# A change to a kernel

A Trainium2 kernel in raw Bass. Each change is traced through the code before it is run; then its result is given, and at the end why.

## The inputs

From the reference program:

~~~python
D_MODEL = 1024
BATCH = 1
SEQ = 512
DEPTH = 1
DEC_BATCH = 8
DEC_SEQ = 4
PAST_LEN = 4096
PAGE_SIZE = 128
MIX_WIDTH = D_MODEL
ATTN_WIDTH = D_MODEL // 2
POOL_WIDTH = MIX_WIDTH - ATTN_WIDTH
HEAD_DIM = 64
N_HEADS = ATTN_WIDTH // HEAD_DIM
IN_WIDTH = 3 * ATTN_WIDTH + POOL_WIDTH
POOL_WINDOWS = (2, 4, 8, 16)
N_POOL_GROUPS = len(POOL_WINDOWS)
POOL_GROUP = POOL_WIDTH // N_POOL_GROUPS
POOL_STATE = max(POOL_WINDOWS) - 1
MOBA_BLOCK = 256
MOBA_TOPK = 3
N_BUCKETS = 32
MAX_DISTANCE = 128
D_FF = 4 * D_MODEL
N_MOD = 6
QCHUNK = 64
EPS = 1e-6
NEG = -1e30
SCALE = HEAD_DIM ** -0.5
kernel_name = 'hymba_moba_pool_adaln_decode_step'
_drawn_inputs = setup_inputs
def setup_inputs(seed: int = 0) -> dict:
    key = jax.random.key(seed)
    ks = jax.random.split(key, 24)
    n_pages = PAST_LEN // PAGE_SIZE
    n_phys = (DEC_BATCH * n_pages * 5) // 4
    f32 = jnp.float32
    def nrm(k, shape, s):
        return jax.random.normal(k, shape, f32) * s
    page_table = jax.random.permutation(ks[5], n_phys)[:DEC_BATCH * n_pages]
    page_table = page_table.reshape(DEC_BATCH, n_pages).astype(jnp.int32)
    return {
        'x_prompt': nrm(ks[0], (BATCH, SEQ, D_MODEL), 1.0),
        'x_sample': nrm(ks[1], (DEC_BATCH, DEC_SEQ, D_MODEL), 1.0),
        'cache_k': nrm(ks[2], (DEPTH, n_phys, PAGE_SIZE, N_HEADS, HEAD_DIM), 1.0),
        'cache_v': nrm(ks[3], (DEPTH, n_phys, PAGE_SIZE, N_HEADS, HEAD_DIM), 1.0),
        'state_pool': nrm(ks[4], (DEPTH, DEC_BATCH, POOL_STATE, POOL_WIDTH), 1.0),
        'page_table': page_table,
        'c_prompt': nrm(ks[6], (BATCH, D_MODEL), 1.0),
        'c_sample': nrm(ks[7], (DEC_BATCH, D_MODEL), 1.0),
        'w_ada': nrm(ks[8], (DEPTH, D_MODEL, N_MOD * D_MODEL), 0.02),
        'b_ada': nrm(ks[9], (DEPTH, N_MOD * D_MODEL), 0.01),
        'norm_mix': 1.0 + nrm(ks[10], (DEPTH, D_MODEL), 0.1),
        'w_in': nrm(ks[11], (DEPTH, D_MODEL, IN_WIDTH), D_MODEL ** -0.5),
        'rel_bias': nrm(ks[12], (N_BUCKETS, N_HEADS), 0.5),
        'w_pool': nrm(ks[13], (DEPTH, N_POOL_GROUPS, POOL_GROUP, POOL_GROUP), POOL_GROUP ** -0.5),
        'pool_scale': 1.0 + nrm(ks[14], (DEPTH, POOL_WIDTH), 0.1),
        'w_out': nrm(ks[15], (DEPTH, MIX_WIDTH, D_MODEL), MIX_WIDTH ** -0.5),
        'norm_mlp': 1.0 + nrm(ks[16], (DEPTH, D_MODEL), 0.1),
        'w_up': nrm(ks[17], (DEPTH, D_MODEL, D_FF), D_MODEL ** -0.5),
        'w_down': nrm(ks[18], (DEPTH, D_FF, D_MODEL), D_FF ** -0.5),
        'norm_final': 1.0 + nrm(ks[19], (D_MODEL,), 0.1),
    }
def setup_inputs(seed=0):
    import zlib
    import numpy as np
    out = dict(_drawn_inputs(seed))
    spreads = {}
    factors = {'cache_k': 3.096, 'cache_v': 2.968, 'b_ada': 3.197, 'rel_bias': 2.906}
    for name, (base, spread) in spreads.items():
        noise = np.random.default_rng([zlib.crc32(name.encode()), seed]).standard_normal(out[name].shape)
        drawn = base * np.exp(spread * noise) if base else spread * noise
        out[name] = __import__('jax').numpy.asarray(drawn.astype(out[name].dtype))
    for name, factor in factors.items():
        out[name] = (out[name] * factor).astype(out[name].dtype)
    return out
~~~

## The kernel

This version passes the check below. Parts that the changes do not touch are left out, as marked.

~~~python
import math
from contextlib import ExitStack
import numpy as np
import concourse.bass as bass
from concourse import mybir
F32 = mybir.dt.float32
F32R = mybir.dt.float32r
I32 = mybir.dt.int32
ALU = mybir.AluOpType
ACT = mybir.ActivationFunctionType
AX = mybir.AxisListType
P = 128
D = 1024
FT = D // P
S = 512
TT = S // P
DB, DT = 8, 4
NS = DB * DT
NH, HD = 8, 64
AW = NH * HD
HP = AW // P
NG = 4
WINDOWS = (2, 4, 8, 16)
STATE = 15
FF = 4096
PAGE = 128
PAGES = 32
N_PHYS = 320
BLOCKS = 16
PPB = 2
TOPK = 3
HT = NH * DT
NMOD = 6 * FT
SH1, SC1, G1, SH2, SC2, G2 = (i * FT for i in range(6))
EPS = 1e-6
NEG = -1e30
SCALE = HD ** -0.5
PIECE = 512
SLOTS = 4
VEC_MIX, VEC_MLP, VEC_POOL, VECS = NMOD, NMOD + FT, NMOD + 2 * FT, NMOD + 2 * FT + NG
REV = 2 * P + P - 1
# ... lines 42 to 47 left out
QUADS = P // HT
UNITS = PAGES // QUADS
# ... lines 50 to 56 left out
def bucket(n):
    n = max(n, 0)
    if n < 16:
        return n
    return min(16 + int(math.log(n / 16) / math.log(8) * 16), 31)
def shape_constants():
# ... lines 63 to 79 left out
    for i in range(REV):
        rel = 2 * P - 1 - i
        if rel >= 0:
            c32[bucket(rel), o + i] = 1.0
        else:
            cmask[:, i] = NEG
    c32[31, C32["far"][0]:C32["far"][1]] = 1.0
# ... lines 87 to 101 left out
def decoder_step(nc, x_prompt, x_sample, cache_k, cache_v, state_pool, page_table, c_prompt, c_sample, w_ada, b_ada,
# ... lines 103 to 106 left out
    with ctx:
        def sb(name, shape, dt=F32):
            return ctx.enter_context(nc.sbuf_tensor(name, shape, dt))
        def sem(name):
            return ctx.enter_context(nc.semaphore(name))
        def shared(suffix, dt, stack):
            sizes = (("hT", [P, FT, S]), ("gT", [P, HP, S]), ("kT", [P, HP, S]), ("rwT", [P, 2 * FT * S]),
                     ("W", [P, 4, 4096]), ("mixT", [P, FT, S]))
            return [stack.enter_context(nc.sbuf_tensor(name + suffix, shape, dt)) for name, shape in sizes]
# ... lines 116 to 122 left out
        def const(name):
            return cst[:, C128[name][0]:C128[name][1]]
# ... lines 125 to 133 left out
        ring = rw[:, 0:FT * S].rearrange("p (s g n) -> p s g n", s=SLOTS, g=PPB)
# ... lines 135 to 142 left out
        QBD = sb("QBD", [P, DB, HP, HT])
# ... lines 144 to 182 left out
        LB = 3
# ... lines 184 to 197 left out
        relrows = rw[0:32, 6144:6144 + 6 * P].rearrange("p (s r) -> p s r", s=6)
        ada_sums = [rw[:, 7168:7168 + PIECE], rstd[:, :]]
        qT = gT
        v_tok = rw[:, 0:2048].rearrange("p (t n) -> p t n", t=TT)
# ... lines 202 to 204 left out
        UP = S + 16
# ... lines 206 to 213 left out
        PS = ctx.enter_context(nc.psum_tensor("PS", [P, 8, 512], F32))
        def bank(i, parts=P, n=512, off=0):
            return PS[0:parts, i, off:off + n]
        def sems(names):
            return [sem(n) for n in names.split()]
# ... lines 219 to 221 left out
        up_landed = [sem(f"up_landed{i}") for i in range(4)]
        tail_landed = [sem(f"tail_landed{i}") for i in range(6)]
        kv_landed = [sem(f"kv_landed{i}") for i in range(SLOTS)]
        bias_out, bias_back, row_out, outs, y_out = sems("bias_out bias_back row_out outs y_out")
# ... lines 226 to 248 left out
        up_high, up_low, dn_high, dn_low = sems("up_high up_low dn_high dn_low")
        so_ps, so_ev, ssq, sms_ps, sroot, h2s_ready = sems("so_ps so_ev ssq sms_ps sroot h2s_ready")
        so_copied, so_fold, sup_copied, sup_fold, sdn_copied, sdn_fold = sems(
            "so_copied so_fold sup_copied sup_fold sdn_copied sdn_fold")
        sup_ps, srelu, ssqr, sdn_ps, xs_done = sems("sup_ps srelu ssqr sdn_ps xs_done")
        fin_ps, fin_ss, fin_root, fin_y = sems("fin_ps fin_ss fin_root fin_y")
        scratch = nc.dram_tensor("bias_scratch", [NH, REV], F32, kind="Internal").ap()
        block = ctx.enter_context(nc.Block())
        wada = w_ada.rearrange("l (k p) n -> (l p) k n", p=P)
        win_d = w_in.rearrange("l (k p) n -> (l p) k n", p=P)
        wout_d = w_out.rearrange("l (k p) n -> (l p) k n", p=P)
        wup_d = w_up.rearrange("l (k p) n -> (l p) k n", p=P)
        wdown_d = w_down.rearrange("l (c k p) n -> (l c) p k n", p=P, k=PIECE // P)
        ck = cache_k.rearrange("l n p h d -> (l n) p (h d)")
        cv = cache_v.rearrange("l n p h d -> (l n) p (h d)")
# ... lines 264 to 269 left out
        PRE_SLOT = [0, 1, 2, 3, 0, 2, 0, 2] + [1, 0, 3, 2] * 2 + [1, 0]
        N_PRE = 18
        UP_SLOT, DOWN_SLOT = 2, 3
        UP_HIGH, DOWN_HIGH = 0, 1
        PARTS = 4
        PRE_USES = PRE_SLOT.count(DOWN_SLOT)
        N_CH = FF // PIECE
        def pre_piece(n):
            if n < 4:
                return wada[:, :, n * PIECE:(n + 1) * PIECE]
            if n < 8:
                return win_d[:, :, (n - 4) * PIECE:(n - 3) * PIECE]
            if n < 16:
                return wada[:, :, (n - 4) * PIECE:(n - 3) * PIECE]
            return wout_d[:, :, (n - 16) * PIECE:(n - 15) * PIECE]
        def wslot(s, cols=PIECE):
            return W[:, s, :].rearrange("p (k n) -> p k n", n=cols)
        def pre_landed(n):
            return w_landed[PRE_SLOT[n]], 16 * PRE_SLOT[:n + 1].count(PRE_SLOT[n])
        LAST = DB - 1
        def k_seq(b, j):
            return 2 * BLOCKS * b - BLOCKS + j
        def v_seq(b, j, more):
            return 2 * BLOCKS * b + (2 * BLOCKS if more else BLOCKS) + j
        ROUNDS = BLOCKS // SLOTS
        def k_landed(b, j):
            return 16 * PPB * (ROUNDS * (2 * b - 1) + j // SLOTS + 1)
        def v_landed(b, j, more):
            return 16 * PPB * (ROUNDS * (2 * b + (2 if more else 1)) + j // SLOTS + 1)
        tail_slots = [mixT[:, :, :].rearrange("p a b -> p (a b)"), W[:, UP_HIGH, :], W[:, UP_SLOT, :],
                      hT[:, :, :].rearrange("p a b -> p (a b)"), W[:, DOWN_HIGH, :], W[:, DOWN_SLOT, :]]
        TAIL_SLOTS = len(tail_slots)
        N_TAIL = 2 + 2 * N_CH
        def tail_slot(n, cols=PIECE):
            return tail_slots[n % TAIL_SLOTS].rearrange("p (k n) -> p k n", n=cols)
        def part(slot, q, memory=W):
            if slot in (UP_SLOT, UP_HIGH):
                return memory[:, slot, :].rearrange("p (k n) -> p k n", n=PIECE)[:, :, q * P:(q + 1) * P]
            return memory[:, slot, 1024 * q:1024 * q + 1024]
        def rows_part(slot, q, memory=W):
            return memory[:, slot, 1024 * q:1024 * q + 1024]
        def split_slot(s, cols=PIECE):
            return W_split[:, s, :].rearrange("p (k n) -> p k n", n=cols)
        ROWS = TT + 3
        FD, FP = 5, 6
        FC = 14
        UP_PASSES = HP * FT * 3
        LATE_UP = 40
        UP_PAGES = 30
        WIN_STEPS = 2 * sum(range(1, NG + 1)) + NG * 5
        @block.sync
        def _(sp):
            sp.dma_start(c_tok[0:1, :], c_prompt).then_inc(c_in, 16)
            sp.dma_start(c_tok[1:1 + DB, :], c_sample).then_inc(c_in, 16)
            sp.dma_start(cst[:, :], c128).then_inc(cst_in, 16)
            sp.dma_start(x_tok, x_prompt.rearrange("b (t p) d -> p (b t) d", p=P)).then_inc(x_in, 16)
# ... lines 326 to 348 left out
            def load_block(cache, b, j, seq):
                slot = j % SLOTS
                _, phys = nc.values_load_multi_w_load_instructions(pages[0:1, bass.ds(b * PAGES + PPB * j, PPB)],
                                                                   engines=[mybir.EngineType.SP])
                if not (isinstance(seq, int) and seq < SLOTS):
                    sp.wait_ge(kv_used, seq - SLOTS + 1)
                for pg in range(PPB):
                    sp.dma_start(ring[:, slot, pg, :], cache[bass.ds(phys[pg], 1), :, :].rearrange("a p n -> (a p) n"))\
                      .then_inc(kv_landed[slot], 16)
            def load_up(b, m):
                sp.dma_start(wslot(UP_SLOT)[:, :, m * P:(m + 1) * P], wup_d[:, :, bass.ds(b * PIECE + m * P, P)])\
                  .then_inc(up_landed[m], 16)
            def load_down(b):
                sp.dma_start(wslot(DOWN_SLOT, D), wdown_d[bass.ds(b, 1), :, :, :]
                             .rearrange("a p k n -> (a p) k n")).then_inc(w_landed[DOWN_SLOT], 16)
            sp.wait_ge(ada_part, 12)
# ... lines 365 to 367 left out
            sp.wait_ge(outs, 16 * 3)
            for j in range(BLOCKS):
                load_block(ck, 0, j, j)
            with sp.Fori(0, LAST) as b:
                for j in range(BLOCKS):
                    load_block(ck, b + 1, j, k_seq(b + 1, j))
                    if j == SLOTS:
                        load_down(b)
                    if j in (8, 12, 15):
                        m = (8, 12, 15).index(j)
                        sp.wait_ge(up_ps, HP * b + m + 1)
                        load_up(b + 1, m)
                for j in range(BLOCKS):
                    load_block(cv, b, j, v_seq(b, j, True))
                    if j == 2:
                        sp.wait_ge(up_ps, HP * (b + 1))
                        load_up(b + 1, HP - 1)
            sp.dma_start(nfb, bass.AP(norm_final.tensor, 0, [[0, P], [1, D]])).then_inc(nf_in, 16)
            def load_tail(n):
                i = n // 2 - 1
                if n < 2:
                    sp.dma_start(tail_slot(n), wout_d[:, :, n * PIECE:(n + 1) * PIECE]).then_inc(tail_landed[n % TAIL_SLOTS], 16)
                elif n % 2 == 0:
                    sp.dma_start(tail_slot(n), wup_d[:, :, i * PIECE:(i + 1) * PIECE]).then_inc(tail_landed[n % TAIL_SLOTS], 16)
                else:
                    sp.dma_start(tail_slot(n, D), wdown_d[i, :, :, :]).then_inc(tail_landed[n % TAIL_SLOTS], 16)
            for j in range(BLOCKS):
                load_block(cv, LAST, j, v_seq(LAST, j, False))
                if j == SLOTS - 1:
                    sp.wait_ge(dn_ps, FT * LAST)
                    load_down(LAST)
                    sp.wait_ge(qk, UNITS * DB)
                    load_tail(0)
            sp.wait_ge(up_ps, HP * DB)
            for n in (1, 2, 3):
                load_tail(n)
            sp.wait_ge(dn_ps, FT * DB)
            for n in range(4, N_TAIL):
                if n in (TAIL_SLOTS, TAIL_SLOTS + 1):
                    sp.wait_ge(so_ps, 1)
                elif n > TAIL_SLOTS + 1:
                    sp.wait_ge((sup_ps, sdn_ps)[n % 2], (n - TAIL_SLOTS) // 2)
                load_tail(n)
            for t in range(TT):
                sp.wait_ge(fin_y, t + 1)
                sp.dma_start(ypd[t, :, :], ybuf[t]).then_inc(y_out, 16)
            sp.wait_ge(fin_y, TT + 1)
            sp.dma_start(ysd, ybuf[TT][0:NS, :]).then_inc(y_out, 16)
            sp.wait_ge(bias_out, 16)
            sp.wait_ge(row_out, 16 * ROWS)
            sp.wait_ge(outs, 16 * 3)
            sp.wait_ge(y_out, 16 * (TT + 1))
        @block.gpsimd
        def _(pool):
            pool.memset(QBD[:, :, :, :], 0.0).then_inc(qbd_zero, 1)
            pool.dma_start(pool_sample[0, :, 0:STATE - DT, :], state_pool[0, :, DT:STATE, :]).then_inc(outs, 16)
            step = [0]
            def chain(ins):
                step[0] += 1
                ins.then_inc(win_step, 1)
                pool.wait_ge(win_step, step[0])
            def stream_low(high, high_done, ready):
                for f in range(FT):
                    pool.wait_ge(high_done, f + 1)
                    pool.tensor_tensor(h_lo[:, f, :], hT[:, f, :], high[:, f, :], ALU.subtract).then_inc(ready, 1)
# ... lines 433 to 451 left out
            L = STATE + DT
# ... lines 453 to 470 left out
            def take_queries(b, first=False):
                if first:
                    pool.wait_ge(projs_ev, 1)
                else:
                    pool.wait_ge(qk, UNITS * b)
                pool.tensor_copy(qcur[:, :, :], QBD[:, bass.ds(b, 1), :, :].rearrange("p a h c -> p (a h) c"))\
                    .then_inc(q_cur, 1)
            def squares(b):
                for m in range(HP):
                    pool.wait_ge(relu_ev, HP * b + m + 1)
                    pool.tensor_tensor(kT[:, m, :], kT[:, m, :], kT[:, m, :], ALU.mult).then_inc(sqr_ev, 1)
                    pool.wait_ge(sqr_ev, HP * b + m + 1)
                    pool.wait_ge(g_high, HP * b + m + 1)
                    pool.tensor_tensor(g_lo[:, m, :], kT[:, m, :], g_hi[:, m, :], ALU.subtract)\
                        .then_inc(g_low, 1)
# ... lines 486 to 492 left out
        def _(act):
# ... lines 494 to 508 left out
            def in_weights_high(i):
                n = 4 + i
                act.wait_ge(*pre_landed(n))
                if i < 2:
                    act.wait_ge(ada_part, 2 * i + 2)
                for q in range(PARTS):
                    act.activation(rows_part(PRE_SLOT[n] + 1, q, W_split), rows_part(PRE_SLOT[n], q), ACT.Copy)\
                       .then_inc(in_high, 1)
# ... lines 517 to 524 left out
            for g in range(16):
                act.wait_ge(proj_ps, g + 1)
                src = bank(2 + g % 2)
                if g < 4:
                    act.activation(qT[:, g, :], src, ACT.Copy, scale=SCALE).then_inc(proj_ev, 1)
                elif g < 8:
                    act.activation(kT[:, g - 4, :], src, ACT.Copy).then_inc(proj_ev, 1)
                elif g < 12:
                    act.activation(v_tok[:, g - 8, :], src, ACT.Copy).then_inc(proj_ev, 1)
                else:
                    if g == 12:
                        act.wait_ge(pads, 1)
# ... lines 537 to 541 left out
            def attention_out(hp):
                act.activation(mixT[:, hp, :], bank(4 + hp % 2), ACT.Copy).then_inc(at_out_ev, 1)
            def exponentials(a):
                n, s = (a % TT + 1) * P, a % LB
                act.wait_ge(at_max, a + 1)
                act.activation(logits[:, s, 0:n], logits[:, s, 0:n], ACT.Exp, bias=stat[:, s:s + 1],
                               accum_out=stat[:, LB + s:LB + s + 1]).then_inc(at_exp, 1)
# ... lines 549 to 572 left out
            def keys_out(b, n, first=False):
                j, pg, u = n // PPB, n % PPB, n // QUADS
                if pg == 0:
                    act.wait_ge(kt_ps, BLOCKS * b + j + 1)
                else:
                    act.wait_ge(kv_used, (j if first else k_seq(b, j)) + 1)
                if n % QUADS == 0 and not (first and u < 2):
                    act.wait_ge(qk, UNITS * b + u - 1)
                act.activation(ktb[:, u % 2, :, n % QUADS * P:(n % QUADS + 1) * P],
                               bank(pg).rearrange("p (h n) -> p h n", h=HP), ACT.Copy).then_inc(kt_ev, 1)
            def exps(b):
                act.wait_ge(fin_dve, FD * b + 3)
                act.activation(probs, probs, ACT.Exp, accum_out=rowsum[:, 0:1]).then_inc(fin_exp, 1)
            def probs_out(b, half):
                act.wait_ge(fin_pe, FP * b + 4 + half)
                act.activation(probsT[:, 512 * half:512 * half + 512], bank(7), ACT.Copy).then_inc(pT_out, 1)
            def relu(b, m):
                act.wait_ge(up_ps, HP * b + m + 1)
                act.activation(kT[:, m, :], bank(5 + m % 2), ACT.Relu).then_inc(relu_ev, 1)
            def hidden_high(b, m):
                act.wait_ge(sqr_ev, HP * b + m + 1)
                act.activation(g_hi[:, m, :], kT[:, m, :], ACT.Copy).then_inc(g_high, 1)
            def weights_high(b, q, slot, high, done):
                if slot == UP_SLOT:
                    act.wait_ge(up_landed[q], 16 * (b + 1))
                if slot == DOWN_SLOT and q == 0:
                    act.wait_ge(w_landed[slot], 16 * (PRE_USES + b + 1))
                act.activation(part(high, q, W_split), part(slot, q), ACT.Copy).then_inc(done, 1)
# ... lines 601 to 643 left out
            def final_norm(t):
                n = P if t < TT else NS
                act.wait_ge(fin_ps, t + 1)
                act.activation(junk[0:n, :], PS[0:n, 4 + 2 * (t % 2):6 + 2 * (t % 2), :].rearrange("p a b -> p (a b)"),
                               ACT.Square, accum_out=fstat[0:n, t, 0:1]).then_inc(fin_ss, 1)
                act.wait_ge(fin_ss, t + 1)
                act.activation(fstat[0:n, t, 1:2], fstat[0:n, t, 0:1], ACT.Sqrt, bias=eps[0:n, 0:1], scale=1.0 / D)\
                   .then_inc(fin_root, 1)
# ... lines 652 to 661 left out
        def _(dve):
            steps = [0]
            def link(ins):
                steps[0] += 1
                ins.then_inc(dve_chain, 1)
                dve.wait_ge(dve_chain, steps[0])
# ... lines 668 to 708 left out
            def ada_out(p):
                dve.wait_ge(ada_part, p + 1)
                if p:
                    dve.wait_ge(ada_ps, p)
                dve.tensor_copy(ada_sums[p >= 4], bank(p % 2 if p < 4 else 7)).then_inc(ada_copied, 1)
            def modulation(p):
                dve.wait_ge(ada_ps, p + 1)
                dve.tensor_tensor(mods[:, 4 * p:4 * p + 4, :],
                                  bank(2 if p < 4 else 7, P, 4 * (1 + DB)).rearrange("p (m c) -> p m c", m=4),
                                  vecs[:, 4 * p:4 * p + 4][:, :, None].to_broadcast([P, 4, 1 + DB]), ALU.add)\
                   .then_inc(ada_ev, 1)
            def weighted(which, scale, vec):
                link(dve.tensor_scalar(mod_a[:, which, :, :], mods[:, scale:scale + FT, :], 1.0, None, ALU.add))
                link(dve.tensor_tensor(mod_a[:, which, :, :], mod_a[:, which, :, :],
                                       vecs[:, vec:vec + FT][:, :, None].to_broadcast([P, FT, 1 + DB]), ALU.mult))
            def per_token(table):
                return table[:, :, 1:1 + DB][:, :, :, None].to_broadcast([P, FT, DB, DT])
            def split(tile):
                return tile[:, :, :].rearrange("p f (b t) -> p f b t", b=DB)
            def modulate_sample(which, shift):
                link(dve.tensor_tensor(hTs[:, :, :], xTs[:, :, :], rstds[:, None, :].to_broadcast([P, FT, NS]), ALU.mult))
                link(dve.tensor_tensor(split(hTs), split(hTs), per_token(mod_a[:, which, :, :]), ALU.mult))
                return dve.tensor_tensor(split(hTs), split(hTs), per_token(mods[:, shift:shift + FT, :]), ALU.add)
            def modulate_prompt(which, shift, raw):
                for f in range(FT):
                    link(dve.tensor_tensor(hT[:, f, :], xT[:, f, :], rstd[:, :], ALU.mult))
                    dve.tensor_scalar(hT[:, f, :], hT[:, f, :], mod_a[:, which, f, 0:1], mods[:, shift + f, 0:1],
                                      ALU.mult, ALU.add).then_inc(raw, 1)
# ... lines 737 to 749 left out
            def sample_sums_out(i):
                dve.wait_ge(samp_part, i + 1)
                if i:
                    dve.wait_ge(projs_ps, i)
                dve.tensor_copy(sample_sums, bank(4)).then_inc(samp_copied, 1)
            def in_weights_low(i):
                for q in range(PARTS):
                    dve.wait_ge(in_high, PARTS * i + q + 1)
                    dve.tensor_tensor(rows_part(PRE_SLOT[4 + i], q, W_split), rows_part(PRE_SLOT[4 + i], q),
                                      rows_part(PRE_SLOT[4 + i] + 1, q, W_split), ALU.subtract).then_inc(in_low, 1)
# ... lines 760 to 793 left out
            def logits_in(a):
                h, i = a // TT, a % TT
                n, near = (i + 1) * P, P if i == 0 else 2 * P
                s = a % LB
                dve.wait_ge(at_scores, a + 1)
# ... lines 799 to 808 left out
            def normalize(a):
                n, s = (a % TT + 1) * P, a % LB
                dve.wait_ge(at_exp, a + 1)
                link(dve.reciprocal(stat[:, LB + s:LB + s + 1], stat[:, LB + s:LB + s + 1]))
                dve.tensor_scalar(logits[:, s, 0:n], logits[:, s, 0:n], stat[:, LB + s:LB + s + 1], None,
                                  ALU.mult).then_inc(at_norm, 1)
            def rows(r):
                dve.wait_ge(row_ps, r + 1)
                if r < TT:
                    dve.tensor_copy(rows_k[:, r, :], bank(6)).then_inc(row_ev, 1)
                else:
                    n = NS if r < TT + 2 else STATE
                    dve.tensor_copy(rows_s[0:n, r - TT, :], bank(6, n)).then_inc(row_ev, 1)
            dve.wait_ge(near_ev, 4)
# ... lines 823 to 849 left out
            def weights_low(b, q, slot, high, high_done, done):
                dve.wait_ge(high_done, PARTS * b + q + 1)
                dve.tensor_tensor(part(slot, q, W_split), part(slot, q), part(high, q, W_split), ALU.subtract)\
                   .then_inc(done, 1)
            def up_weights_low(b, q):
                weights_low(b, q, UP_SLOT, UP_HIGH, up_high, up_low)
            def down_weights_low(b, q):
                weights_low(b, q, DOWN_SLOT, DOWN_HIGH, dn_high, dn_low)
            def scores_out(b, half):
                dve.wait_ge(qk, UNITS * b + 4 * (half + 1))
                src = bank(2 + half)
                lo, mid, hi = 512 * half, 512 * half + (384 if half else 512), 512 * half + 512
                dve.tensor_reduce(gsum[:, 4 * half:4 * half + 4], src.rearrange("p (u n) -> p u n", n=P), AX.X, ALU.add)
                ins = dve.tensor_scalar(sc[:, lo:mid], src[:, 0:mid - lo], farr[:, 0:1], None, ALU.add)
                if half:
                    ins = dve.tensor_tensor(sc[:, mid:hi], src[:, mid - lo:512], lastr[:, :], ALU.add)
                ins.then_inc(sc_in, 1)
                dve.wait_ge(sc_in, 2 * b + half + 1)
                dve.tensor_reduce(tops[:, 4 * half:4 * half + 4], sc[:, lo:hi].rearrange("p (u n) -> p u n", n=P),
                                  AX.X, ALU.max).then_inc(sc_ev, 1)
            def fchain(ins, b, k):
                ins.then_inc(fin_chain, 1)
                dve.wait_ge(fin_chain, FC * b + k)
            def split_sums(b):
                dve.wait_ge(sc_ev, 2 * b + 2)
                dve.tensor_tensor(gsplit[:, :, :], gsum[:, :, None].to_broadcast([P, UNITS, PPB]),
                                  own_pair[:, None, :].to_broadcast([P, UNITS, PPB]), ALU.mult).then_inc(fin_dve, 1)
# ... lines 877 to 895 left out
            def less_max(b):
                dve.wait_ge(fin_pe, FP * b + 2)
                fchain(dve.tensor_reduce(rowmax[:, 1:2], bank(7, P, QUADS), AX.X, ALU.max), b, 12)
                fchain(dve.tensor_scalar(shift[:, :], penalty[:, :], rowmax[:, 1:2], None, ALU.subtract), b, 13)
                dve.tensor_tensor(probs[:, 0:UNITS * P].rearrange("p (u n) -> p u n", n=P),
                                  sc.rearrange("p (u n) -> p u n", n=P),
                                  shift[:, 0:UNITS, None].to_broadcast([P, UNITS, P]), ALU.add)
                dve.tensor_scalar(probs[:, UNITS * P:], owncur[:, :], shift[:, UNITS:UNITS + 1], None, ALU.add)\
                   .then_inc(fin_dve, 1)
            def take_total(b):
                dve.wait_ge(fin_pe, FP * b + 3)
                fchain(dve.reciprocal(rden[:, :], bank(7, P, 1)), b, 14)
                dve.tensor_copy(probsT[0:NS, UNITS * P:], bank(7, NS, HT, P)).then_inc(fin_dve, 1)
            def down_out(b, m):
                dve.wait_ge(dn_ps, FT * b + m + 1)
                dve.scalar_tensor_tensor(xT[:, m, :], bank(5 + m % 2), mods[:, G2 + m, 0:1], xT[:, m, :],
                                         ALU.mult, ALU.add).then_inc(dn_ev, 1)
            def own_heads(b):
                dve.wait_ge(pv, b + 1)
                dve.scalar_tensor_tensor(heads_out.rearrange("p (h d) -> p h d", h=NH),
                                         bank(4).rearrange("p (h d) -> p h d", h=NH), rden[:, 0:1],
                                         own_head[:, :, None].to_broadcast([P, NH, HD]), ALU.mult, ALU.mult)\
                   .then_inc(fin_dve, 1)
            def attention_sample(b):
                dve.wait_ge(fin_pe, FP * (b + 1))
                dve.tensor_copy(mixS[:, 0:HP, bass.ds(DT * b, DT)], bank(7, P, HP * DT)
                                .rearrange("p (h t) -> p h t", h=HP)).then_inc(at_s, 1)
            def sequence_end(b):
                for m in range(FT):
                    down_out(b, m)
                    if 1 <= m <= PARTS:
                        up_weights_low(b + 1, m - 1)
                    if m == FT - 3:
                        own_heads(b)
                    if m == FT - 2:
                        attention_sample(b)
            scores_out(0, 0)
            for q in range(PARTS):
                up_weights_low(0, q)
            scores_out(0, 1)
            with dve.Fori(0, LAST) as b:
                split_sums(b)
                rank_blocks(b)
                less_max(b)
                take_total(b)
                for half in range(2):
                    down_weights_low(b, 2 * half)
                    down_weights_low(b, 2 * half + 1)
                    scores_out(b + 1, half)
                sequence_end(b)
            split_sums(LAST)
            rank_blocks(LAST)
            less_max(LAST)
            take_total(LAST)
            for q in range(PARTS):
                down_weights_low(LAST, q)
            own_heads(LAST)
            down_out(LAST, 0)
            attention_sample(LAST)
            for m in range(1, 5):
                down_out(LAST, m)
            dve.wait_ge(so_ps, 1)
            dve.tensor_copy(folded, PS[:, 0:2, :]).then_inc(so_copied, 1)
            down_out(LAST, 5)
            dve.wait_ge(so_fold, 1)
            link(dve.tensor_tensor(split(tmpS), bank(2, P, FT * NS).rearrange("p (f b t) -> p f b t", f=FT, b=DB),
                                   per_token(mods[:, G1:G1 + FT, :]), ALU.mult))
            dve.tensor_tensor(xTs[:, :, :], xTs[:, :, :], tmpS[:, :, :], ALU.add).then_inc(so_ev, 1)
            down_out(LAST, 6)
            dve.wait_ge(so_ev, 1)
            dve.wait_ge(sroot, 1)
            link(dve.reciprocal(rstds[:, :], rstds[:, :]))
            modulate_sample(1, SH2).then_inc(h2s_ready, 1)
            down_out(LAST, 7)
            def final_out(t):
                n = P if t < TT else NS
                dve.wait_ge(fin_root, t + 1)
                if t == 0:
                    dve.wait_ge(nf_in, 16)
                link(dve.reciprocal(fstat[0:n, t, 1:2], fstat[0:n, t, 1:2]))
                src = PS[0:n, 4 + 2 * (t % 2):6 + 2 * (t % 2), :].rearrange("p a b -> p (a b)")
                dve.scalar_tensor_tensor(ybuf[t][0:n, :], src, fstat[0:n, t, 1:2], nfb[0:n, :],
                                         ALU.mult, ALU.mult).then_inc(fin_y, 1)
            for i in range(N_CH):
                dve.wait_ge(sup_ps, i + 1)
                dve.tensor_copy(up_sums, bank(0)).then_inc(sup_copied, 1)
                dve.wait_ge(srelu, i + 1)
                dve.tensor_tensor(gS[:, i % 2, :, :], gS[:, i % 2, :, :], gS[:, i % 2, :, :], ALU.mult)\
                   .then_inc(ssqr, 1)
                if 1 <= i <= TT:
                    final_out(i - 1)
            dve.wait_ge(sdn_ps, N_CH)
            dve.tensor_copy(folded, PS[:, 2:4, :]).then_inc(sdn_copied, 1)
            dve.wait_ge(sdn_fold, 1)
            link(dve.tensor_tensor(split(tmpS), bank(1, P, FT * NS).rearrange("p (f b t) -> p f b t", f=FT, b=DB),
# ... lines 991 to 994 left out
        def _(pe):
            def mm(out, lhsT, rhs, start=True, stop=True, **kw):
                return pe.matmul(out, lhsT, rhs, start=start, stop=stop, **kw)
            def quarter(i, g, lhsT, rhs, start, stop, n=512, off=0):
                return mm(PS[HT * g:HT * g + HT, i, off:off + n], lhsT, rhs, start, stop, tile_position=(0, HT * g),
                          skip_group_check=True)
# ... lines 1001 to 1037 left out
            def mean_squares(dst, tile, done, first):
                for f in range(FT):
                    pe.wait_ge(done, first + f + 1)
                    last = mm(dst, ones[:, :], tile[:, f, :], f == 0, f == FT - 1)
                return last
# ... lines 1043 to 1048 left out
            def w_ready(n):
                pe.wait_ge(*pre_landed(n))
            def modulation(p, n):
                w_ready(n)
                if p == 4:
                    pe.wait_ge(own_ev, 1)
                elif p >= 2:
                    pe.wait_ge(ada_copied, p - 1) if p < 4 else pe.wait_ge(ada_ev, p)
                for k in range(FT):
                    last = quarter(p % 2 if p < 4 else 7, k % QUADS, cT[:, k, :], wslot(PRE_SLOT[n])[:, k, :],
                                   k < QUADS, k >= QUADS)
                last.then_inc(ada_part, 1)
            def fold_modulation(p):
                pe.wait_ge(ada_copied, p + 1)
                if p == 0:
                    pe.wait_ge(xt_ev_act, FT // 2)
                elif p < 4:
                    pe.wait_ge(ada_ev, p)
                for m in range(4):
                    last = mm(bank(2 if p < 4 else 7, P, 1 + DB, m * (1 + DB)), ada_sums[p >= 4][:, m * P:(m + 1) * P],
                              same_row[:, 0:1 + DB])
                last.then_inc(ada_ps, 1)
# ... lines 1071 to 1084 left out
            def three_pass(out, w_hi, w_lo, x_hi, x_lo, term, start, stop):
                w, x = ((w_hi, x_hi), (w_hi, x_lo), (w_lo, x_hi))[term]
                return mm(out, w, x, start and term == 0, stop and term == 2)
            def fold_sample(i):
                pe.wait_ge(samp_copied, i + 1)
                if i == 2:
                    mm(bank(7, NS), same_row[:, 0:NS], sample_sums).then_inc(projs_ps, 1)
                    return
                for m in range(4):
                    last = mm(bank((5, 5, 7, 6)[i], P, NS, (i == 1) * P + m * NS), sample_sums[:, m * P:(m + 1) * P],
                              same_row[:, 0:NS])
                last.then_inc(projs_ps, 1)
# ... lines 1097 to 1101 left out
            def project_sample(i):
                w_ready(4 + i)
                for k in range(FT):
                    last = quarter(4, k % QUADS, hTs[:, k, :], wslot(PRE_SLOT[4 + i])[:, k, :], k < QUADS, k >= QUADS)
                last.then_inc(samp_part, 1)
            project_sample(0)
            for i in range(4):
                slot = PRE_SLOT[4 + i]
                low, high = split_slot(slot), split_slot(slot + 1)
                for m in range(4):
# ... lines 1112 to 1115 left out
                    for k in range(FT):
# ... lines 1117 to 1120 left out
                        for term in range(3):
                            if i == 2:
                                last = three_pass(bank(2 + g % 2), first_hi[:, k, tile], h_lo[:, k, tile],
                                                  high[:, k, :], low[:, k, :], term, k == 0, k == FT - 1)
                            else:
                                last = three_pass(bank(2 + g % 2), high[:, k, tile], low[:, k, tile],
                                                  first_hi[:, k, :], h_lo[:, k, :], term, k == 0, k == FT - 1)
# ... lines 1128 to 1138 left out
            def scores(a):
                h, i = a // TT, a % TT
                r, hp = slice(HD * (h % 2), HD * (h % 2) + HD), h // 2
                if a >= 2:
                    pe.wait_ge(at_max, a - 1)
                mm(bank(2 + a % 2, P, (i + 1) * P), qT[r, hp, i * P:(i + 1) * P], kT[r, hp, 0:(i + 1) * P])\
                    .then_inc(at_scores, 1)
            def turn_probs(a):
                pe.wait_ge(at_norm, a + 1)
                if a >= 2:
                    pe.wait_ge(at_pT_ev, a - 1)
                for kt in range(a % TT + 1):
                    last = pe.transpose(bank(a % 2, P, P, kt * P), logits[:, a % LB, kt * P:(kt + 1) * P], ident)
                last.then_inc(at_pT, 1)
            def weigh(a):
                h, i = a // TT, a % TT
                r, hp = slice(HD * (h % 2), HD * (h % 2) + HD), h // 2
                pe.wait_ge(at_pT_ev, a + 1)
                if hp >= 2:
                    pe.wait_ge(at_out_ev, hp - 1)
                for kt in range(i + 1):
                    last = mm(PS[r, 4 + hp % 2, i * P:(i + 1) * P], v_tok[:, kt, HD * h:HD * h + HD],
                              pT[:, a % 2, kt * P:(kt + 1) * P], kt == 0, kt == i)
                last.then_inc(at_out, 1)
            def rows(r):
                pe.wait_ge(row_ev, r) if r else pe.wait_ge(projs_ev, 4)
                for c in range(HP):
                    if r < TT:
                        src, n = kT[:, c, r * P:(r + 1) * P], P
                    elif r == TT:
                        src, n = kTs[:, c, :], NS
                    elif r == TT + 1:
                        src, n = uSn[:, c, :], NS
                    else:
                        src, n = uT[:, c, UP - STATE:UP], STATE
                    last = pe.transpose(bank(6, n, P, c * P), src, ident)
# ... lines 1175 to 1218 left out
            def turn_keys(b, n, known):
                j, pg = n // PPB, n % PPB
                slot = j % SLOTS
                if pg == 0:
                    pe.wait_ge(kv_landed[slot], k_landed(b, j) if not known else 16 * PPB * (j // SLOTS + 1))
                if not (known and n < 2):
                    pe.wait_ge(kt_ev, PAGES * b + n - 1)
                for hp in range(HP):
                    last = pe.transpose(bank(pg, P, P, hp * P).bitcast(F32R), k_pages[:, slot, pg, hp * P:(hp + 1) * P],
                                        ident_r[:, :])
                last.then_inc(kt_ps if pg == 0 else kv_used, 1)
            def score_keys(b, u, known):
                pe.wait_ge(kt_ev, PAGES * b + QUADS * (u + 1))
                if u == 0:
                    pe.wait_ge(q_cur, b + 1)
                half = u // 4
                if u % 4 == 0 and not known:
                    pe.wait_ge(sc_ev, 2 * b + half - 1)
                for hp in range(HP):
                    for g in range(QUADS):
                        last = quarter(2 + half, g, qcur[:, hp, :], ktb[:, u % 2, hp, g * P:(g + 1) * P],
                                       hp == 0, hp == HP - 1, P, u % 4 * P)
                last.then_inc(qk, 1)
            def add_sums(b):
                pe.wait_ge(fin_dve, FD * b + 1)
                mm(bank(7, P, BLOCKS), same_row, gsplit[:, :, :].rearrange("p u g -> p (u g)")).then_inc(fin_pe, 1)
            def spread_max(b):
                pe.wait_ge(fin_dve, FD * b + 2)
                mm(bank(7, P, QUADS), same_row, quadmax[:, :]).then_inc(fin_pe, 1)
            def total(b):
                pe.wait_ge(fin_exp, b + 1)
                mm(bank(7, P, 1), same_row, rowsum[:, :])
                pe.transpose(bank(7, NS, P, P), probs[:, UNITS * P:], ident).then_inc(fin_pe, 1)
            def turn_probs(b, half):
                if half == 0:
                    pe.wait_ge(fin_dve, FD * b + 4)
                else:
                    pe.wait_ge(pT_out, 2 * b + 1)
                for u in range(4):
                    lo = (4 * half + u) * P
                    last = pe.transpose(bank(7, P, P, u * P), probs[:, lo:lo + P], ident)
                last.then_inc(fin_pe, 1)
            def up(b, first, end):
                for i in range(first, end):
                    m, k, term = i // (3 * FT), i % (3 * FT) // 3, i % 3
                    if i % (3 * FT) == 0:
                        pe.wait_ge(up_low, PARTS * b + m + 1)
                    if m >= 2 and i % (3 * FT) == 0:
                        pe.wait_ge(relu_ev, HP * b + m - 1)
                    cols = slice(m * P, (m + 1) * P)
                    ins = three_pass(bank(5 + m % 2), split_slot(UP_HIGH)[:, k, cols], split_slot(UP_SLOT)[:, k, cols],
                                     h_hi[:, k, :], h_lo[:, k, :], term, k == 0, k == FT - 1)
                    if i % (3 * FT) == 3 * FT - 1:
                        ins.then_inc(up_ps, 1)
            def down(b, m):
                if m == 0:
                    pe.wait_ge(dn_low, PARTS * (b + 1))
                    pe.wait_ge(g_low, HP * (b + 1))
                if m >= 2:
                    pe.wait_ge(dn_ev, FT * b + m - 1)
                cols = slice(m * P, (m + 1) * P)
                for k in range(HP):
                    for term in range(3):
                        last = three_pass(bank(5 + m % 2), split_slot(DOWN_HIGH, D)[:, k, cols],
                                          split_slot(DOWN_SLOT, D)[:, k, cols], g_hi[:, k, :], g_lo[:, k, :], term,
                                          k == 0, k == HP - 1)
                last.then_inc(dn_ps, 1)
            def weigh_values(b, more):
                pe.wait_ge(pT_out, 2 * b + 2)
                for u in range(UNITS):
                    for g in range(QUADS):
                        n = QUADS * u + g
                        j, pg = n // PPB, n % PPB
                        if pg == 0:
                            pe.wait_ge(kv_landed[j % SLOTS], v_landed(b, j, more))
                        last = quarter(4, g, probsT[:, n * HT:(n + 1) * HT], ring[:, j % SLOTS, pg, :], u == 0,
                                       u == UNITS - 1 and g > 0)
                    last.then_inc(kv_used, PPB)
                    if more and 1 <= u < FT - 1:
                        down(b, u - 1)
                    if not more and u < LATE_UP // 8:
                        up(b, UP_PASSES - LATE_UP + 8 * u, UP_PASSES - LATE_UP + 8 * u + 8)
                quarter(4, 0, probsT[0:NS, UNITS * P:], vS[:, :], False, True).then_inc(pv, 1)
                down(b, FT - 2 if more else 0)
                pe.wait_ge(fin_dve, FD * (b + 1))
                for hp in range(HP):
                    last = mm(bank(7, P, DT, hp * DT), heads_out[:, hp * P:(hp + 1) * P], own_token)
                last.then_inc(fin_pe, 1)
                down(b, FT - 1 if more else 1)
            pe.wait_ge(at_pT_ev, NH * TT)
            pe.wait_ge(out_ev, FT)
# ... lines 1310 to 1328 left out
                        total(b)
                    if n == 18:
                        turn_probs(b, 0)
                    if n == 22:
                        turn_probs(b, 1)
                    if 1 <= n <= UP_PAGES:
                        up(b, UP_PASSES * (n - 1) // UP_PAGES, UP_PASSES * n // UP_PAGES)
                score_keys(b + 1, UNITS - 1, False)
                weigh_values(b, True)
            add_sums(LAST)
            for n in range((UP_PASSES - LATE_UP) // 8):
                up(LAST, 8 * n, 8 * n + 8)
                if n == 2:
                    spread_max(LAST)
                if n == 4:
                    total(LAST)
                if n == 5:
                    turn_probs(LAST, 0)
                if n == 6:
                    turn_probs(LAST, 1)
            weigh_values(LAST, False)
            for m in range(2, 5):
                down(LAST, m)
            def piece_landed(n):
                pe.wait_ge(tail_landed[n % TAIL_SLOTS], 16 * (n // TAIL_SLOTS + 1))
            pe.wait_ge(at_s, DB)
            for c in range(D // PIECE):
                piece_landed(c)
                for k in range(FT):
                    last = quarter(c, k % QUADS, mixS[:, k, :], tail_slot(c)[:, k, :], k < QUADS, k >= QUADS)
            last.then_inc(so_ps, 1)
            def fold(dst, src, m):
                return mm(bank(dst, P, NS, m * NS), src[:, m * P:(m + 1) * P], same_row[:, 0:NS])
            down(LAST, 5)
            folded_flat = folded.rearrange("p a n -> p (a n)")
            pe.wait_ge(so_copied, 1)
            for m in range(FT):
                last = fold(2, folded_flat, m)
            last.then_inc(so_fold, 1)
            down(LAST, 6)
            pe.wait_ge(ssq, 1)
            for f in range(FT):
                last = mm(bank(1, P, NS), ones[:, :], hTs[:, f, :], f == 0, f == FT - 1)
            last.then_inc(sms_ps, 1)
            down(LAST, 7)
            def final_rows(t):
                pe.wait_ge(dn_ev, FT * N_CH) if t < TT else pe.wait_ge(xs_done, 1)
                if t >= 2:
                    pe.wait_ge(fin_y, t - 1)
                for f in range(FT):
                    if t < TT:
                        src, n = xT[:, f, t * P:(t + 1) * P], P
                    else:
                        src, n = xTs[:, f, :], NS
                    last = pe.transpose(bank(4 + 2 * (t % 2) + f // 4, n, P, f % 4 * P), src, ident)
                last.then_inc(fin_ps, 1)
            pe.wait_ge(h2s_ready, 1)
            for i in range(N_CH):
                piece_landed(2 + 2 * i)
                for k in range(FT):
                    last = quarter(0, k % QUADS, hTs[:, k, :], tail_slot(2 + 2 * i)[:, k, :], k < QUADS, k >= QUADS)
                last.then_inc(sup_ps, 1)
                pe.wait_ge(sup_copied, i + 1)
                for m in range(HP):
                    last = fold(1, up_sums, m)
                last.then_inc(sup_fold, 1)
                piece_landed(3 + 2 * i)
                pe.wait_ge(ssqr, i + 1)
                for c in range(D // PIECE):
                    for k in range(HP):
                        last = quarter(2 + c, k, gS[:, i % 2, k, :],
                                       tail_slot(3 + 2 * i, D)[:, k, c * PIECE:(c + 1) * PIECE], i == 0, i == N_CH - 1)
                last.then_inc(sdn_ps, 1)
                if 1 <= i <= TT:
# ... lines 1403 to 1408 left out
_INS = ["x_prompt", "x_sample", "cache_k", "cache_v", "state_pool", "page_table", "c_prompt", "c_sample", "w_ada",
        "b_ada", "norm_mix", "w_in", "rel_bias", "w_pool", "pool_scale", "w_out", "norm_mlp", "w_up", "w_down",
        "norm_final"]
_OUTS = [(1, S, D), (DB, DT, D), (1, 1, S, NH, HD), (1, 1, S, NH, HD), (1, 1, STATE, AW), (1, DB, DT, NH, HD),
         (1, DB, DT, NH, HD), (1, DB, STATE, AW)]
def kernel(**inputs):
# ... lines 1415 to 1422 left out
    for name, a in host:
        arrays[f"in_{name}_dram"] = a
        args.append(nc.dram_tensor(f"in_{name}_dram", a.shape, _mybir.dt.from_np(a.dtype), kind="ExternalInput").ap())
    for i, shape in enumerate(_OUTS):
        args.append(nc.dram_tensor(f"out_{i}_dram", shape, F32, kind="ExternalOutput").ap())
# ... lines 1428 to 1431 left out
~~~

## The check

Each version is built for the chip and then run in the instruction-level simulator with its race detector on. The run must end, and the outputs must be finite and agree with the reference within bounds. A version can fail by a data race, a semaphore race, a deadlock, NaN or inf, wrong values, a read of memory that it has not written, or a refusal by the build. The simulator fills memory that was never written with NaN and refuses most reads of bytes that still belong to an earlier tile.

## Change 1, to the kernel above

~~~diff
--- before.py
+++ after.py
@@ -299,9 +299,14 @@
         tail_slots = [mixT[:, :, :].rearrange("p a b -> p (a b)"), W[:, UP_HIGH, :], W[:, UP_SLOT, :],
                       hT[:, :, :].rearrange("p a b -> p (a b)"), W[:, DOWN_HIGH, :], W[:, DOWN_SLOT, :]]
         TAIL_SLOTS = len(tail_slots)
+        def tail_place(n):
+            return n if n < 4 else (0, 1, 4, 5, 2, 3)[(n - 4) % TAIL_SLOTS]
         N_TAIL = 2 + 2 * N_CH
+        def tail_lands(n):
+            at = tail_place(n)
+            return tail_landed[at], 16 * [tail_place(i) for i in range(n + 1)].count(at)
         def tail_slot(n, cols=PIECE):
-            return tail_slots[n % TAIL_SLOTS].rearrange("p (k n) -> p k n", n=cols)
+            return tail_slots[tail_place(n)].rearrange("p (k n) -> p k n", n=cols)
         def part(slot, q, memory=W):
             if slot in (UP_SLOT, UP_HIGH):
                 return memory[:, slot, :].rearrange("p (k n) -> p k n", n=PIECE)[:, :, q * P:(q + 1) * P]
@@ -386,11 +391,11 @@
             def load_tail(n):
                 i = n // 2 - 1
                 if n < 2:
-                    sp.dma_start(tail_slot(n), wout_d[:, :, n * PIECE:(n + 1) * PIECE]).then_inc(tail_landed[n % TAIL_SLOTS], 16)
+                    sp.dma_start(tail_slot(n), wout_d[:, :, n * PIECE:(n + 1) * PIECE]).then_inc(tail_landed[tail_place(n)], 16)
                 elif n % 2 == 0:
-                    sp.dma_start(tail_slot(n), wup_d[:, :, i * PIECE:(i + 1) * PIECE]).then_inc(tail_landed[n % TAIL_SLOTS], 16)
+                    sp.dma_start(tail_slot(n), wup_d[:, :, i * PIECE:(i + 1) * PIECE]).then_inc(tail_landed[tail_place(n)], 16)
                 else:
-                    sp.dma_start(tail_slot(n, D), wdown_d[i, :, :, :]).then_inc(tail_landed[n % TAIL_SLOTS], 16)
+                    sp.dma_start(tail_slot(n, D), wdown_d[i, :, :, :]).then_inc(tail_landed[tail_place(n)], 16)
             for j in range(BLOCKS):
                 load_block(cv, LAST, j, v_seq(LAST, j, False))
                 if j == SLOTS - 1:
@@ -401,11 +406,12 @@
             sp.wait_ge(up_ps, HP * DB)
             for n in (1, 2, 3):
                 load_tail(n)
+            sp.wait_ge(so_ps, 1)
+            load_tail(4)
+            load_tail(5)
             sp.wait_ge(dn_ps, FT * DB)
-            for n in range(4, N_TAIL):
-                if n in (TAIL_SLOTS, TAIL_SLOTS + 1):
-                    sp.wait_ge(so_ps, 1)
-                elif n > TAIL_SLOTS + 1:
+            for n in range(6, N_TAIL):
+                if n >= 8:
                     sp.wait_ge((sup_ps, sdn_ps)[n % 2], (n - TAIL_SLOTS) // 2)
                 load_tail(n)
             for t in range(TT):
@@ -952,21 +958,21 @@
             own_heads(LAST)
             down_out(LAST, 0)
             attention_sample(LAST)
-            for m in range(1, 5):
-                down_out(LAST, m)
+            down_out(LAST, 1)
             dve.wait_ge(so_ps, 1)
             dve.tensor_copy(folded, PS[:, 0:2, :]).then_inc(so_copied, 1)
-            down_out(LAST, 5)
+            down_out(LAST, 2)
             dve.wait_ge(so_fold, 1)
             link(dve.tensor_tensor(split(tmpS), bank(2, P, FT * NS).rearrange("p (f b t) -> p f b t", f=FT, b=DB),
                                    per_token(mods[:, G1:G1 + FT, :]), ALU.mult))
             dve.tensor_tensor(xTs[:, :, :], xTs[:, :, :], tmpS[:, :, :], ALU.add).then_inc(so_ev, 1)
-            down_out(LAST, 6)
+            down_out(LAST, 3)
             dve.wait_ge(so_ev, 1)
             dve.wait_ge(sroot, 1)
             link(dve.reciprocal(rstds[:, :], rstds[:, :]))
             modulate_sample(1, SH2).then_inc(h2s_ready, 1)
-            down_out(LAST, 7)
+            for m in range(4, FT):
+                down_out(LAST, m)
             def final_out(t):
                 n = P if t < TT else NS
                 dve.wait_ge(fin_root, t + 1)
@@ -1347,10 +1353,8 @@
                 if n == 6:
                     turn_probs(LAST, 1)
             weigh_values(LAST, False)
-            for m in range(2, 5):
-                down(LAST, m)
             def piece_landed(n):
-                pe.wait_ge(tail_landed[n % TAIL_SLOTS], 16 * (n // TAIL_SLOTS + 1))
+                pe.wait_ge(*tail_lands(n))
             pe.wait_ge(at_s, DB)
             for c in range(D // PIECE):
                 piece_landed(c)
@@ -1359,18 +1363,19 @@
             last.then_inc(so_ps, 1)
             def fold(dst, src, m):
                 return mm(bank(dst, P, NS, m * NS), src[:, m * P:(m + 1) * P], same_row[:, 0:NS])
-            down(LAST, 5)
+            down(LAST, 2)
             folded_flat = folded.rearrange("p a n -> p (a n)")
             pe.wait_ge(so_copied, 1)
             for m in range(FT):
                 last = fold(2, folded_flat, m)
             last.then_inc(so_fold, 1)
-            down(LAST, 6)
+            down(LAST, 3)
             pe.wait_ge(ssq, 1)
             for f in range(FT):
                 last = mm(bank(1, P, NS), ones[:, :], hTs[:, f, :], f == 0, f == FT - 1)
             last.then_inc(sms_ps, 1)
-            down(LAST, 7)
+            for m in range(4, FT):
+                down(LAST, m)
             def final_rows(t):
                 pe.wait_ge(dn_ev, FT * N_CH) if t < TT else pe.wait_ge(xs_done, 1)
                 if t >= 2:
~~~

### Trace

1. The hunks in order.
   - Hunk 1: adds `tail_place(n)` and `tail_lands(n)`; `tail_slot` indexes by `tail_place`. Buffers: mixT, hT and the four W slots.
   - Hunk 2: `load_tail` increments `tail_landed[tail_place(n)]`.
   - Hunk 3: SP waits `so_ps` and loads pieces 4 and 5 before the `dn_ps` wait; the remaining loop runs from 6, with the extra wait from 8.
   - Hunk 4: DVE moves `down_out(LAST, 2..7)` around the sample steps.
   - Hunk 5: PE drops `down(LAST, 2..4)` ahead of the output projection; `piece_landed` uses `tail_lands`.
   - Hunk 6: PE runs down 2 after `so_ps`, down 3 after `so_fold`, and 4 to 7 after `sms_ps`. Banks 0, 1, 2, 5 and 6.

2. The placement, for N_TAIL = 2 + 2*8 = 18. Pieces 0..3 go to places 0, 1, 2, 3. Then 4→0, 5→1, 6→4, 7→5, 8→2, 9→3, 10→0, 11→1, 12→4, 13→5, 14→2, 15→3, 16→0, 17→1. Places 0..5 are mixT, UP_HIGH, UP_SLOT, hT, DOWN_HIGH and DOWN_SLOT. All indices lie in 0..5, and `tail_landed` has six semaphores.

3. Does each overwrite wait for the reader of the piece that it replaces? Piece 4 replaces 0 and piece 5 replaces 1. PE reads both in the `quarter(c, ...)` loop, whose last matmul carries `last.then_inc(so_ps, 1)`; the SP line `sp.wait_ge(so_ps, 1)` precedes both loads. The Trainium skill says that matmuls start and complete in program order, so that one increment covers piece 0 too.

   Pieces 6 and 7 take DOWN_HIGH and DOWN_SLOT after `sp.wait_ge(dn_ps, FT * DB)`, that is 64, the last increment of down(LAST, 7). That matmul is the last reader of the split down weights. DVE's reads of the high part ended before `dn_low`, for which down(LAST, 0) waits.

   For n >= 8 the wait is `(sup_ps, sdn_ps)[n % 2], (n - TAIL_SLOTS) // 2`. n = 8: sup_ps >= 1, replaced piece 2 = 2 + 2*0, read by i = 0. n = 9: sdn_ps >= 1, piece 3, i = 0. n = 10: sup_ps >= 2, piece 4, i = 1. n = 12: sup_ps >= 3, piece 6, i = 2. n = 17: sdn_ps >= 5, piece 11 = 3 + 2*4, i = 4, the fifth increment. The new rotation always replaces piece n - 6 from n = 8 on, so the formula fits at both ends.

4. Do the landing counts match? `tail_lands(n)` counts earlier uses of the place. Piece 4: place 0 seen at 0 and 4, so 32. Piece 6: place 4 seen once, so 16. Piece 8: 32. Piece 10: 48. Piece 16: place 0 at 0, 4, 10, 16, so 64. SP issues each in rising n, each adding 16.

   The Trainium skill warns that two DMAs in flight on one semaphore can let a wait pass early. For place 0, piece 4 is issued only after `so_ps`, which follows `piece_landed(0)` at 16; later ones likewise follow a read of the earlier piece. One transfer at most is in flight per semaphore.

5. Are mixT and UP_HIGH otherwise free when pieces 4 and 5 arrive early, while down 2..7 still run? Down reads `split_slot(DOWN_HIGH, D)`, `split_slot(DOWN_SLOT, D)`, `g_hi` and `g_lo`. UP_HIGH and mixT already hold pieces 1 and 0 at that time, landed before `so_ps`, so a second write there adds no new victim: anything living in those bytes would already be gone. The source views are of the same weight tensors and widths.

6. Can SP's earlier `so_ps` wait close a cycle? so_ps needs pieces 0 and 1, which SP loads before it, and `at_s` >= 8. The last at_s comes from `attention_sample(LAST)`, which follows `down_out(LAST, 0)` on DVE; these need down 0 and the fin_pe matmul in `weigh_values`, whose value pages and `load_down(LAST)` SP has issued by then. Nothing before so_ps needs pieces 4 or later. The wait is met.

7. PE and DVE by hand, with dn counts relative to FT*LAST = 56.
   - PE: down 0, heads to bank 7, down 1 (no dn_ev wait for m < 2), then waits at_s.
   - DVE: own_heads, down_out 0 (dn_ev 1), attention_sample, down_out 1 (dn_ev 2), waits so_ps.
   - PE: so_ps, down 2 (needs dn_ev 1), waits so_copied. DVE copies banks 0:2, then down_out 2 (needs dn_ps 3, given by down 2).
   - PE: folds into bank 2, so_fold, down 3 (needs dn_ev 2), waits ssq.
   - DVE: reads bank 2, so_ev, down_out 3 (dn_ps 4 given), waits sroot.
   - PE after ssq: mean squares in bank 1, sms_ps, down 4 (needs dn_ev 3), down 5 (needs dn_ev 4, given before the sroot wait), down 6 (needs dn_ev 5).
   - DVE leaves sroot through ACT's answer to sms_ps, modulates, then down_out 4..7 supply the rest.

   The part of ACT between so_ev and sroot is left out (lines 601 to 643) and unchanged; on the printed waits every turn is supplied.

8. Can a bank be shared by two engines? Down m uses `bank(5 + m % 2)`: down 3 writes bank 6 after dn_ev 2, when down_out 1 has read bank 6; down 4 writes bank 5 after down_out 2. The projection writes banks 0 and 1, last read by ACT in `keys_out`; the final `score_keys` had PE wait for all those kt_ev counts. Fold writes bank 2 after so_copied; DVE's `scores_out` read of bank 2 is earlier in DVE order. Mean squares write bank 1 only after so_copied, when DVE has left it. Bank 7 is read by `attention_sample` before at_s.

9. Is any scratch written earlier than it may be? `folded`, `tmpS`, `hTs` and `rstds` have allocations that are left out. In the version before, they were written while down 5..7 were still to run, so they could not hold xT, mods, g_hi, g_lo or the down weights. Removing down 2..4 from in front leaves more passes of the same operands pending. The removed PE loop carried only the dn_ev waits of `down(m)`, which move with it. ACT and Pool work for the last sequence ends before g_low and dn_low, both met at down 0.

10. What follows h2s_ready? PE reaches it after down 7, so bank 0 for `sup_ps` is written after so_copied, bank 1 after sroot, and bank 2 after DVE read the fold. `final_rows` waits `dn_ev` >= FT * N_CH = 64, and N_CH = DB = 8, so banks 4..7 stay untouched until every down_out has ended. Each xT row block m is still updated exactly once per sequence, and accumulation order inside each down is unchanged, so the values are the same.

11. The forecast weighs only reorderings, with every overwrite, count and bank closed. The riskiest new access is piece 4 into mixT and piece 5 into UP_HIGH before the downs end; `sp.wait_ge(so_ps, 1)` closes it. The remaining doubt lies in unseen aliases and ACT's unseen tail. A pass is forecast.

Verdict before the run: it passes the check (chance of passing: 91 in 100).

### Result

The version passed the check.

## Why change 1 passed

A near version failed with a data race:

~~~text
RaceCondition: Single-core race (core 0)
WRITE(mixT) without proper synchronization with prior op WRITE(mixT) that updates tail_landed0 to 32, but this WRITE only waited on tail_landed0 >= 16. Both are SDMA packets (numbered per (queue, engine) ring, over the whole run, in the order their producers registered them): prior is packets on HWDGE queue of SP (qSPDynamicHW) engines 0,1,2,3,4,5,6,7,8,9,10,11,12,13,14,15 (#592 on engine 0); current is packets on HWDGE queue of SP (qSPDynamicHW) engines 0,1,2,3,4,5,6,7,8,9,10,11,12,13,14,15 (#596 on engine 0): same ring (engine 0), but no packet from #592 up to (not including) #596 carries DM [cut]
[cut]
~~~

From that version to this one:

~~~diff
--- before.py
+++ after.py
@@ -301,5 +301,5 @@
         TAIL_SLOTS = len(tail_slots)
         def tail_place(n):
-            return n if n < 4 else (n - 4) % TAIL_SLOTS if n < 6 else (n - 2) % TAIL_SLOTS
+            return n if n < 4 else (0, 1, 4, 5, 2, 3)[(n - 4) % TAIL_SLOTS]
         N_TAIL = 2 + 2 * N_CH
         def tail_lands(n):
~~~

The place most likely to break is the reuse of a tail place. SP loads piece n >= 8 after `sp.wait_ge((sup_ps, sdn_ps)[n % 2], (n - TAIL_SLOTS) // 2)`, which proves only that PE has read piece n - 6. So place(n) must equal place(n - 6).

`(0, 1, 4, 5, 2, 3)[(n - 4) % TAIL_SLOTS]` keeps that: piece 8 takes place 2 after sup_ps >= 1 (piece 2 read), and piece 10 takes place 0 after sup_ps >= 2 (piece 4 read).

The near version's `(n - 2) % TAIL_SLOTS` put piece 8 in place 0, mixT, where piece 4 lies. The wait was still sup_ps >= 1, but piece 4 is read at i = 1, the second increment. Nothing had waited for piece 4's landing. The message fits: the prior write raises tail_landed0 to 32 (piece 4), while the later one knew only 16 (piece 0). The later one is likely piece 8; the message names no piece. Piece 9 over piece 5 in place 1 had the same gap by the code; no message for it is printed.

The rule comes from the code's wait arithmetic and the message. The Trainium skill adds that DMAs on one queue are not ordered in completion, so a shared ring does not help.

On a chip. No chip run of this version is shown, and a pass in the simulator leaves that open.

The trace in hindsight. Step 3 decided it: "always replaces piece n - 6 from n = 8 on" is exactly what the near version loses, and step 4's counts recount correctly.

Step 9 is false in "they were written while down 5..7 were still to run": that range fits only `folded`. `tmpS` is written after so_fold, which PE issues after down 5, so only down 6 and 7 are left. `rstds` is inverted after sroot, behind the mean squares that follow down 6, so only down 7 is left.

Step 9 rested on left-out allocations and step 7 on ACT's left-out tail; the pass settles both for the simulator. Step 11 named piece 4 as riskiest, while the near run broke at its overwrite.

To carry over. When a change remaps pieces to buffer slots but keeps a wait computed from the piece number, list for each piece which earlier piece it replaces and check that the wait reaches that piece's reader, above all where the rotation changes.
